# A change to a kernel

A Trainium2 kernel in Tile for eight cores. Each change is traced through the code before it is run; then its result is given, and at the end why.

## The inputs

From the reference program:

~~~python
D_MODEL = 1024
BATCH = 1
SEQ = 1024
DEPTH = 1
DEC_BATCH = 1
DEC_SEQ = 256
PAST_LEN = 128
GLA_HEADS = 4
GLA_DK = 64
GLA_DV = 128
GLA_GATE_RANK = 16
GLA_GATE_NORMALIZER = 16.0
GLA_CHUNK = 64
FNET_GROUPS = 4
FNET_GROUP_DIM = 128
PEER_HEADS = 8
PEER_NKEYS = 128
PEER_EXPERTS = PEER_NKEYS * PEER_NKEYS
PEER_QDIM = 256
PEER_TOPK = 16
PEER_TOKEN_BLOCK = 128
PLE_DIM = 256
LN_EPS = 1e-5
RMS_EPS = 1e-6
DEEPNORM_ALPHA = (2.0 * DEPTH) ** 0.25
DEEPNORM_BETA = (8.0 * DEPTH) ** -0.25
QK_WIDTH = GLA_HEADS * GLA_DK
V_WIDTH = GLA_HEADS * GLA_DV
F_WIDTH = FNET_GROUPS * FNET_GROUP_DIM
OFF_Q = 0
OFF_K = OFF_Q + QK_WIDTH
OFF_V = OFF_K + QK_WIDTH
OFF_R = OFF_V + V_WIDTH
OFF_AF = OFF_R + V_WIDTH
OFF_AB = OFF_AF + GLA_GATE_RANK
OFF_F = OFF_AB + GLA_GATE_RANK
IN_COLS = OFF_F + F_WIDTH
kernel_name = 'hybrid_gla_fnet_peer_encoder'
_drawn_inputs = setup_float32
def setup_float32(seed: int = 0) -> dict:
    key = jax.random.key(0)
    ks = jax.random.split(key, 27)
    f32 = jnp.float32
    nrm = lambda k, shape, scale: jax.random.normal(k, shape, f32) * scale
    d = D_MODEL
    return {
        'x_prompt': nrm(ks[0], (BATCH, SEQ, d), 1.0),
        'x_sample': nrm(ks[1], (DEC_BATCH, DEC_SEQ, d), 1.0),
        'p_prompt': nrm(ks[2], (DEPTH, BATCH, SEQ, PLE_DIM), 1.0),
        'p_sample': nrm(ks[3], (DEPTH, DEC_BATCH, DEC_SEQ, PLE_DIM), 1.0),
        'w_in': nrm(ks[4], (DEPTH, d, IN_COLS), d ** -0.5),
        'w_af2': nrm(ks[5], (DEPTH, GLA_GATE_RANK, QK_WIDTH), GLA_GATE_RANK ** -0.5),
        'b_af': nrm(ks[6], (DEPTH, QK_WIDTH), 0.1),
        'w_ab2': nrm(ks[7], (DEPTH, GLA_GATE_RANK, QK_WIDTH), GLA_GATE_RANK ** -0.5),
        'b_ab': nrm(ks[8], (DEPTH, QK_WIDTH), 0.1),
        'gla_norm_g': 1.0 + nrm(ks[9], (DEPTH, GLA_DV), 0.02),
        'w_ao': nrm(ks[10], (DEPTH, V_WIDTH, d), V_WIDTH ** -0.5),
        'w_fo': nrm(ks[11], (DEPTH, F_WIDTH, d), F_WIDTH ** -0.5),
        'w_mg': nrm(ks[12], (DEPTH, d, 2 * d), d ** -0.5),
        'b_mg': nrm(ks[13], (DEPTH, 2 * d), 0.02),
        'w_o': nrm(ks[14], (DEPTH, d, d), DEEPNORM_BETA * d ** -0.5),
        'ln1_g': 1.0 + nrm(ks[15], (DEPTH, d), 0.02),
        'ln1_b': nrm(ks[16], (DEPTH, d), 0.02),
        'w_pq': nrm(ks[17], (DEPTH, d, PEER_HEADS * PEER_QDIM), d ** -0.5),
        'peer_keys': nrm(ks[18], (DEPTH, PEER_HEADS, 2, PEER_NKEYS, PEER_QDIM // 2), (PEER_QDIM // 2) ** -0.5),
        'peer_u': nrm(ks[19], (DEPTH, PEER_EXPERTS, d), d ** -0.5),
        'peer_v': nrm(ks[20], (DEPTH, PEER_EXPERTS, d), DEEPNORM_BETA),
        'w_pg': nrm(ks[21], (DEPTH, d, d), d ** -0.5),
        'w_pe': nrm(ks[22], (DEPTH, PLE_DIM, d), DEEPNORM_BETA * PLE_DIM ** -0.5),
        'ln2_g': 1.0 + nrm(ks[23], (DEPTH, d), 0.02),
        'ln2_b': nrm(ks[24], (DEPTH, d), 0.02),
    }
def setup_float32(seed=0):
    import zlib
    import numpy as np
    out = dict(_drawn_inputs(seed))
    spreads = {}
    factors = {'b_af': 3.037,
     'b_ab': 3.08,
     'gla_norm_g': 3.555,
     'b_mg': 4.754,
     'ln2_g': 2.903,
     'ln2_b': 2.849}
    for name, (base, spread) in spreads.items():
        noise = np.random.default_rng([zlib.crc32(name.encode()), seed]).standard_normal(out[name].shape)
        drawn = base * np.exp(spread * noise) if base else spread * noise
        out[name] = jnp.asarray(drawn.astype(out[name].dtype))
    for name, factor in factors.items():
        out[name] = (out[name] * factor).astype(out[name].dtype)
    return out
def setup_inputs():
    return {k: jnp.asarray(v).astype(jnp.bfloat16) for k, v in setup_float32(0).items()}
~~~

## The kernel

This version passes the check below. Parts that the changes do not touch are left out, as marked.

~~~python
import numpy as np
import ml_dtypes
import concourse.bass as bass
from concourse import mybir
from concourse.kernels.custom_comms.mesh import (
    tile_mesh_allgather_device,
    tile_mesh_alltoall_device,
    tile_mesh_einops_device,
    tile_mesh_reducescatter_device,
)
BF = mybir.dt.bfloat16
F32 = mybir.dt.float32
I32 = mybir.dt.int32
ACT = mybir.ActivationFunctionType
OP = mybir.AluOpType
AX = mybir.AxisListType
ALPHA = 2.0 ** 0.25
GROUPS = [list(range(8))]
OFF_Q, OFF_K, OFF_V, OFF_R, OFF_A, OFF_F = 0, 256, 512, 1024, 1536, 1568
SEGS = [(0, 1, 16, 0), (1, 1, 8, 16), (2, 1, 5, 24), (3, 1, 4, 29), (4, 1, 3, 33), (5, 3, 2, 36), (8, 8, 1, 42)]
NC_ = 50
WARM = 32
def input_shard_spec():
    c = ("core_a", "core_b", "hbm")
    return {"peer_u": (None, c, None), "peer_v": (None, c, None)}
def _consts():
    bf = ml_dtypes.bfloat16
# ... lines 28 to 40 left out
    def dft(n, half):
        k = np.arange(n)
        out = []
        for d in range(2):
            tt = np.arange(half) if d == 0 else n - 1 - np.arange(half)
            a = 2 * np.pi * ((np.outer(tt, k)) % n) / n
            if n == 1024:
                m = np.concatenate([np.cos(a[:, 0:512]), -np.sin(a[:, 0:512]), np.cos(a[:, 512:514])], 1) / np.sqrt(n)
            else:
                m = np.concatenate([np.cos(a), -np.sin(a)], 1) / np.sqrt(n)
            out.append(m)
        return np.stack(out)
    return (c2.astype(bf), cst.astype(bf), dft(1024, 512).astype(bf), dft(256, 128).astype(bf))
def kernel(tc, ins, outs):
    nc = tc.nc
    V, S, G, T, SY = nc.vector, nc.scalar, nc.gpsimd, nc.tensor, nc.sync
# ... lines 57 to 61 left out
    ds_d = nc.inline_tensor(dsn, "k_ds")
    pid = nc.partition_id()
    hd = pid // 2
    dr = pid % 2
    DS = bass.ds
    from contextlib import ExitStack
    es = ExitStack()
    pool = es.enter_context(tc.tile_pool(name="pers", bufs=1))
    arena = es.enter_context(tc.tile_pool(name="arena", bufs=1))
    psp = es.enter_context(tc.psum_pool(name="ps", bufs=8))
    ET = mybir.EngineType
    es.enter_context(tc.manual_schedule(engines={ET.PE, ET.SP, ET.Activation}))
    KB = 1024
    def ps(shape=None, dt=F32):
        return psp.tile(shape or [128, 512], dt, tag="ps", name="ps")
    def sb(p, shape, dt, name):
        return p.tile(shape, dt, name=name, tag=name)
    def nbytes(shape, dt):
        n = 1
        for d_ in shape[1:]:
            n *= d_
        return n * mybir.dt.size(dt)
    def at(off, shape, dt, name, bufs=1):
        return arena.tile(shape, dt, name=name, tag=name, bufs=bufs, offset=int(off * KB))
    class Bump:
        def __init__(self, lo, hi):
            self.cur, self.hi = int(lo * KB), int(hi * KB)
        def __call__(self, shape, dt, name, bufs=1):
            n = (nbytes(shape, dt) + 31) // 32 * 32
            t = arena.tile(shape, dt, name=name, tag=name, bufs=bufs, offset=self.cur)
            self.cur += n * bufs
            assert self.cur <= self.hi, (name, self.cur, self.hi)
            return t
    c2 = sb(pool, [128, 256], BF, "c2")
    cst = sb(pool, [128, 768], BF, "cst")
# ... lines 97 to 99 left out
    def x_load(b):
        xb = at(58, [128, 1024], BF, "xb", bufs=10)
        if b < 8:
            src = ins["x_prompt"][0, DS(dr * ((7 - 2 * b) * 128) + b * 128, 128), :]
        else:
            src = ins["x_sample"][0, DS(dr * ((1 - 2 * (b - 8)) * 128) + (b - 8) * 128, 128), :]
        SY.dma_start(out=xb[:], in_=src)
        return xb
    xbs = [x_load(0)]
    SY.dma_start(out=c2[:], in_=c2_d[DS(dr, 1), :, :].rearrange("o p f -> (o p) f"))
    dm_n = np.zeros((2, 128, 2), np.float32)
    for d in range(2):
# ... lines 112 to 116 left out
    permd, mask = c2[:, 0:128], c2[:, 128:256]
    ident, rev, dftd, iota = cst[:, 0:128], cst[:, 128:256], cst[:, 256:512], cst[:, 512:640]
    b4_sb = cst[:, 640:768]
    identf = sb(pool, [128, 128], F32, "identf")
# ... lines 121 to 126 left out
    G.memset(epsr[:], 1e-6)
    epsl = sb(pool, [128, 1], F32, "epsl")
    G.memset(epsl[:], 1e-5 / (ALPHA * ALPHA))
    esc = sb(pool, [128, 1], F32, "esc")
    G.memset(esc[0:64, :], 1.0 / 16)
    G.memset(esc[64:128, :], -1.0 / 16)
    stg = sb(pool, [21, 128], BF, "stg")
    col = sb(pool, [128, 21], F32, "col")
    hbmg = sb(pool, [128, 2], F32, "hbmg")
    hglag = sb(pool, [128, 1], F32, "hglag")
    nbias = sb(pool, [128, 1], F32, "nbias")
    def column_params():
        stp = ps([128, 64], BF)
        T.transpose(stp[:, 0:21], stg[:, :], ident[0:21, 0:21])
        V.tensor_copy(out=col[:], in_=stp[:, 0:21])
        V.tensor_scalar_mul(hbmg[:], col[:, 0:2], 0.5)
        V.tensor_scalar_mul(hglag[:], col[:, 18:19], 0.5)
        V.tensor_sub(nbias[:], col[:, 19:20], col[:, 20:21])
        V.scalar_tensor_tensor(out=nbias[:], in0=nbias[:], scalar=dmk[:, 1:2], in1=col[:, 19:20], op0=OP.mult, op1=OP.subtract)
    rab = Bump(114, 143)
    xTo = rab([128, 8, 160], BF, "xTo")
    xaP = rab([128, 1024], BF, "xaP")
    xaS = rab([32, 1024], BF, "xaS")
    orP = rab([128, 8, 128], BF, "orP")
    orS = rab([32, 8, 128], BF, "orS")
    fr = rab([128, 8, 160], BF, "fr")
    osP = rab([128, 8, 128], BF, "osP")
    osS = rab([32, 8, 128], BF, "osS")
    fs = rab([128, 8, 160], BF, "fs")
    rab.cur += 4096
    kb = at(107, [128, 16, 128], BF, "kb")
    keysT = rab([128, 16, 128], BF, "keysT")
    pT = rab([128, 2, 160], BF, "pT")
    ppP = at(47, [128, 256], BF, "ppP")
    ppS = at(47.5, [32, 256], BF, "ppS")
    cp_rr = [0]
    def evac(out, in_):
        cp_rr[0] ^= 1
        if cp_rr[0]:
            V.tensor_copy(out=out, in_=in_)
        else:
            S.copy(out=out, in_=in_)
    ra = Bump(187, 202)
    xT = at(143, [128, 8, 1280], BF, "xT")
    wr = ins["w_in"][0, :, :].rearrange("(k p) c -> p k c", p=128)
    wqk = ra([128, 8, 128], BF, "wqk")
    wva = ra([128, 8, 160], BF, "wva")
    wf = ra([128, 8, 128], BF, "wf")
    wg2 = ra([128, 128], BF, "wg2")
    dfs = ra([128, 512], BF, "dfs")
    vt = ra([128, 10, 128], BF, "vt")
    ktok = ra([128, 10, 64], BF, "ktok")
    r54 = Bump(74, 88.5)
    fT = r54([128, 640], BF, "fT")
    Y = r54([128, 5, 256], BF, "Y")
    aT = r54([128, 1280], BF, "aT")
    wmgc = r54([128, 8, 256], BF, "wmgc")
    dfp = at(98, [128, 4, 1026], BF, "dfp")
    rs32 = Bump(32, 47)
    sp = rs32([128, 1280], F32, "sp")
    Ef = rs32([128, 1280], F32, "Ef")
    B = rs32([128, 10, 128], F32, "B")
    Bf = B[:].rearrange("p c t -> p (c t)")
    GRP = ((0, 512), (512, 512), (1024, 256))
    G.dma_start(out=wg2[0:16, 0:64], in_=ins["w_af2"][0, :, DS(hd * 64, 64)])
    G.dma_start(out=wg2[16:32, 0:64], in_=ins["w_ab2"][0, :, DS(hd * 64, 64)])
    G.dma_start(out=stg[19:20, 0:64], in_=ins["b_af"][:, DS(hd * 64, 64)])
    G.dma_start(out=stg[20:21, 0:64], in_=ins["b_ab"][:, DS(hd * 64, 64)])
    G.dma_start(out=stg[19:20, 64:128], in_=ins["b_af"][:, DS(hd * 64, 64)])
    G.dma_start(out=stg[20:21, 64:128], in_=ins["b_ab"][:, DS(hd * 64, 64)])
    S.dma_start(out=stg[2:10, :], in_=ins["ln1_g"][0, :].rearrange("(k p) -> k p", p=128))
    S.dma_start(out=stg[10:18, :], in_=ins["ln1_b"][0, :].rearrange("(k p) -> k p", p=128))
    S.dma_start(out=stg[18:19, :], in_=ins["gla_norm_g"][:, :])
    G.dma_start(out=stg[0:2, :], in_=ins["b_mg"][0, DS(pid * 256, 256)].rearrange("(k p) -> k p", p=128))
    def va_block(b):
        p = ps()
        for k in range(8):
            mm(p[:, 0:128], xT[:, k, b * 128:(b + 1) * 128], wva[:, k, 0:128], start=(k == 0), stop=(k == 7))
        S.copy(out=vt[:, b, :], in_=p[:, 0:128])
    def gate_rank(g):
        c0, n = GRP[g]
        p = ps()
        for k in range(8):
            q = k % 4
            mm(p[32 * q:32 * q + 32, 0:n], wva[:, k, 128:160], xT[:, k, c0:c0 + n], start=(k < 4), stop=(k > 3), tile_position=(0, 32 * q))
        V.tensor_scalar_mul(aT[:, c0:c0 + n], p[:, 0:n], dmk[:, 0:1])
    def gate_group(g):
        c0, n = GRP[g]
        p = ps()
        mm(p[:, 0:n], wg2[:], aT[:, c0:c0 + n], start=True, stop=True)
        S.activation(out=sp[:, c0:c0 + n], in_=p[:, 0:n], func=ACT.Softplus, scale=-1.0, bias=nbias[:])
    def gate_scan(g):
        c0, n = GRP[g]
        V.tensor_tensor_scan(out=Bf[:, c0:c0 + n], data0=ones[:].to_broadcast([128, n]), data1=sp[:, c0:c0 + n],
                             initial=(Bf[:, c0 - 1:c0] if g == 1 else 0.0), op0=OP.mult, op1=OP.add)
        b0, nb = c0 // 128, n // 128
        (V if g == 2 else G).tensor_tensor(out=Ef[:, c0:c0 + n].rearrange("p (c t) -> p c t", c=nb), in0=B[:, b0:b0 + nb, 63:64].to_broadcast([128, nb, 128]),
                        in1=B[:, b0:b0 + nb, :], op=OP.subtract)
    qkp = []
    def qk_mm(g):
        c0, n = GRP[g]
        p = ps()
        for k in range(8):
            mm(p[:, 0:n], wqk[:, k, :], xT[:, k, c0:c0 + n], start=(k == 0), stop=(k == 7))
        qkp.append(p)
    SY.dma_start(out=wva[:, :, 0:128], in_=wr[:, :, DS(hd * 128 + OFF_V, 128)])
    warm0 = sb(pool, [128, 1], F32, "warm0")
    S.activation(out=warm0[:], in_=wrm[:, 0:1], func=ACT.Softplus)
# ... lines 235 to 239 left out
    for b in range(10):
        if b:
            xbs.append(x_load(b))
        xb = xbs[b]
        if b == 2:
            SY.dma_start(out=wva[:, :, 128:160], in_=wr[:, :, OFF_A:OFF_A + 32])
            SY.dma_start(out=dmk[:], in_=dm_d[DS(dr, 1), :, :].rearrange("o p f -> (o p) f"))
        if b == 3:
            SY.dma_start(out=cst[:], in_=cst_d[:, :])
        if b == 6:
            SY.dma_start(out=wqk[:, :, 0:64], in_=wr[:, :, DS(hd * 64 + OFF_Q, 64)])
            SY.dma_start(out=wqk[:, :, 64:128], in_=wr[:, :, DS(hd * 64 + OFF_K, 64)])
        pt = ps([128, 8, 128], BF)
        for k in range(8):
            T.transpose(pt[:, k, :], xb[:, k * 128:(k + 1) * 128], permd)
        (S.copy if b in (1, 3, 5, 8) else V.tensor_copy)(out=xT[:, :, b * 128:(b + 1) * 128], in_=pt[:])
        if 0 < b < 4:
            va_block(b - 1)
        elif b > 4:
            va_block(b - 2)
        if b == 4:
            V.tensor_copy(out=identf[:], in_=ident)
            V.tensor_copy(out=iotai[:], in_=iota)
            column_params()
            gate_rank(0)
            V.tensor_copy(out=wg2[0:32, 64:128], in_=wg2[0:32, 0:64])
            for q in range(1, 4):
                V.tensor_copy(out=wg2[32 * q:32 * q + 32, :], in_=wg2[0:32, :])
        if b == 8:
            gate_rank(1)
    gate_rank(2)
    gate_group(0)
    gate_scan(0)
    gate_group(1)
    va_block(8)
    gate_group(2)
    for g in (1, 2):
        gate_scan(g)
    va_block(9)
    for g in range(3):
        qk_mm(g)
    order_a.close()
    SY.dma_start(out=wf[:], in_=wr[:, :, DS(hd * 128 + OFF_F, 128)])
    SY.dma_start(out=dfp[:], in_=dp_d[DS(dr, 1), :, :].rearrange("o (b p) f -> p (o b) f", p=128))
    SY.dma_start(out=dfs[:], in_=ds_d[DS(dr, 1), :, :].rearrange("o p f -> (o p) f"))
    SY.dma_start(out=xaP[:], in_=ins["x_prompt"][0, DS(pid * 128, 128), :])
    SY.dma_start(out=xaS[:], in_=ins["x_sample"][0, DS(pid * 32, 32), :])
    def u_load(b):
        ub = at(163, [128, 1024], BF, "ub2", bufs=5) if 10 <= b < 15 else at(48, [128, 1024], BF, "ub", bufs=5)
        SY.dma_start(out=ub[:], in_=ins["peer_u"][0, b * 128:(b + 1) * 128, :])
        return ub
    ubs = [u_load(b) for b in range(5)]
    SY.dma_start(out=kb[:], in_=ins["peer_keys"][0].rearrange("h p k c -> (h p k) c").rearrange("(q i) c -> q i c", i=16))
    SY.dma_start(out=ppP[:], in_=ins["p_prompt"][0, 0, DS(pid * 128, 128), :])
    SY.dma_start(out=ppS[:], in_=ins["p_sample"][0, 0, DS(pid * 32, 32), :])
    SY.dma_start(out=wmgc[:], in_=ins["w_mg"][0, :, DS(pid * 256, 256)].rearrange("(k p) c -> p k c", p=128))
    wrr = at(58, [128, 8, 512], BF, "wrr")
    SY.dma_start(out=wrr[:], in_=ins["w_in"][0, :, OFF_R:OFF_R + 512].rearrange("(k p) c -> p k c", p=128))
    wfo = at(66, [128, 4, 1024], BF, "wfo")
    SY.dma_start(out=wfo[:], in_=ins["w_fo"][0, :, :].rearrange("(k p) c -> p k c", p=128))
    wao = at(90, [128, 4, 1024], BF, "wao")
    SY.dma_start(out=wao[:], in_=ins["w_ao"][0, :, :].rearrange("(k p) c -> p k c", p=128))
    uT = at(0, [128, 8, 2048], BF, "uT")
    def u_tr(b, ub):
        p = ps([128, 8, 128], BF)
        for k in range(8):
            T.transpose(p[:, k, :], ub[:, k * 128:(k + 1) * 128], ident)
        return p
    def u_transpose(b, ub, e):
        u_evac(b, u_tr(b, ub), e)
    def u_evac(b, p, e):
        if e:
            V.tensor_copy(out=uT[:, :, b * 128:(b + 1) * 128], in_=p[:])
        else:
            S.copy(out=uT[:, :, b * 128:(b + 1) * 128], in_=p[:])
    for (c0, n) in GRP:
        S.activation(out=Ef[:, c0:c0 + n], in_=Ef[:, c0:c0 + n], func=ACT.Exp, scale=esc[:])
    gam = sb(pool, [64, 10], F32, "gam")
    V.tensor_sub(gam[:, 0:9], B[0:64, 0:9, 63], B[0:64, 1:10, 63])
    S.activation(out=gam[:, 0:9], in_=gam[:, 0:9], func=ACT.Exp, scale=1.0 / 16)
    rx = Bump(163, 171)
    fp = [ps(), ps()]
    for (c0, n, p) in ((0, 512, fp[0]), (1024, 128, fp[1])):
        for k in range(8):
            mm(p[:, 0:n], wf[:, k, :], xT[:, k, c0:c0 + n], start=(k == 0), stop=(k == 7))
    qk = rx([128, 1280], BF, "qk")
    k0 = rx([64, 1280], BF, "k0")
    for g in range(3):
        c0, n = GRP[g]
        p = qkp[g]
        V.tensor_mul(qk[:, c0:c0 + n], p[:, 0:n], Ef[:, c0:c0 + n])
        S.copy(out=k0[:, c0:c0 + n], in_=qk[64:128, c0:c0 + n])
    rd = Bump(171, 187)
    sc = rd([128, 10, 128], BF, "sc")
    Tb = rd([64, 10, 128], BF, "Tb")
    Vs = rd([64, 10, 128], F32, "Vs")
    for (b0, nb) in ((0, 4), (4, 4), (8, 2)):
        p = ps([128, 4, 64], BF)
        for c in range(nb):
            T.transpose(p[:, c, :], k0[:, (b0 + c) * 128:(b0 + c + 1) * 128], ident[0:64, 0:64])
        S.copy(out=ktok[:, b0:b0 + nb, :], in_=p[:, 0:nb, :])
        p = ps()
        for c in range(nb):
            cc = b0 + c
            mm(p[:, c * 128:(c + 1) * 128], k0[:, cc * 128:(cc + 1) * 128], qk[0:64, cc * 128:(cc + 1) * 128], start=True, stop=True)
        V.scalar_tensor_tensor(out=sc[:, b0:b0 + nb, :], in0=p[:, 0:nb * 128].rearrange("p (c t) -> p c t", c=nb), scalar=3.0e38,
                               in1=mask.unsqueeze(1).to_broadcast([128, nb, 128]), op0=OP.min, op1=OP.mult)
    for (b0, cl) in ((0, range(0, 4)), (4, range(4, 7)), (8, range(8, 9))):
        p = ps()
# ... lines 349 to 351 left out
        for c in cl:
            j = c - b0
            if c in (0, 8):
                V.tensor_copy(out=Vs[:, c, :], in_=p[0:64, j * 128:(j + 1) * 128])
            else:
                V.scalar_tensor_tensor(out=Vs[:, c, :], in0=Vs[:, c - 1, :], scalar=gam[:, c - 1:c], in1=p[0:64, j * 128:(j + 1) * 128],
                                       op0=OP.mult, op1=OP.add)
# ... lines 359 to 361 left out
    for b in range(5):
        p = ps()
        mm(p[:, 0:256], fT[:, b * 128:(b + 1) * 128], dftd, start=True, stop=True)
        S.copy(out=Y[:, b, :], in_=p[:, 0:256])
    pc, pn = ps(), ps()
    pn1 = ps([128, 2], F32)
    for b in range(4):
        mm(pc[:], Y[:, b, 0:128], dfp[:, b, 0:512], start=(b == 0), stop=(b == 3))
        mm(pn1[:], Y[:, b, 0:128], dfp[:, b, 1024:1026], start=(b == 0), stop=(b == 3))
    for b in range(4):
        mm(pn[:], Y[:, b, 128:256], dfp[:, b, 512:1024], start=(b == 0), stop=(b == 3))
    dcs = r54([128, 512], F32, "dcs")
    S.copy(out=dcs[:], in_=pc[:])
    dns = r54([128, 512], F32, "dns")
    S.copy(out=dns[:], in_=pn[:])
    V.tensor_add(fs[:, 0:4, 0:128], dcs[:].rearrange("p (s t) -> p s t", s=4), dns[:].rearrange("p (s t) -> p s t", s=4))
    for s_ in range(5, 8):
        hi = 1024 - 128 * s_
        G.tensor_sub(fs[:, s_, 0:128], dcs[:, hi:hi - 128:-1], dns[:, hi:hi - 128:-1])
    G.tensor_sub(fs[:, 4, 1:128], dcs[:, 511:384:-1], dns[:, 511:384:-1])
    V.tensor_copy(out=fs[:, 4, 0:1], in_=pn1[:, 0:1])
    p = ps()
    for cs in range(2):
        mm(p[:, 0:256], Y[:, 4, cs * 128:(cs + 1) * 128], dfs[:, cs * 256:(cs + 1) * 256], start=(cs == 0), stop=(cs == 1))
    evac(fs[:, :, 128:160], p[:, 0:256].rearrange("p (s t) -> p s t", s=8))
    tile_mesh_alltoall_device(tc, fr[:], fs[:], replica_groups=GROUPS)
    wo = at(98, [128, 8, 1024], BF, "wo")
    SY.dma_start(out=wo[:], in_=ins["w_o"][0, :, :].rearrange("(k p) c -> p k c", p=128))
    keys_v = keysT[:].rearrange("c g (k i) -> c i g k", i=16)
    def keys_transpose(q):
        p = ps([128, 8, 128], BF)
        for k in range(8):
            T.transpose(p[:, k, :], kb[:, 8 * q + k, :], ident)
        for k in range(8):
            (V.tensor_copy if k % 2 else S.copy)(out=keys_v[:, 8 * q + k, :, :], in_=p[:, k, :].rearrange("c (g k) -> c g k", k=8))
    def p_transpose():
        p = ps([128, 2, 160], BF)
        for k in range(2):
            T.transpose(p[:, k, 0:128], ppP[:, k * 128:(k + 1) * 128], ident)
        for k in range(2):
            T.transpose(p[:, k, 128:160], ppS[:, k * 128:(k + 1) * 128], ident[0:32, 0:32])
        S.copy(out=pT[:], in_=p[:])
    def x_transpose(q):
        p = ps([128, 4, 160], BF)
        for k in range(4):
            kk = 4 * q + k
            T.transpose(p[:, k, 0:128], xaP[:, kk * 128:(kk + 1) * 128], ident)
        for k in range(4):
            kk = 4 * q + k
            T.transpose(p[:, k, 128:160], xaS[:, kk * 128:(kk + 1) * 128], ident[0:32, 0:32])
        S.copy(out=xTo[:, 4 * q:4 * q + 4, :], in_=p[:])
    for c0 in (0, 4):
        po = [ps() for _ in range(4)]
        for c in range(c0, c0 + 4):
            mm(po[c - c0][:, 0:128], sc[:, c, :], vt[:, c, :], start=True, stop=(c == 0))
        for c in range(max(c0, 1), c0 + 4):
            mm(po[c - c0][:, 0:128], qk[0:64, c * 128:(c + 1) * 128], Tb[:, c, :], start=False, stop=True)
        for c in range(c0, c0 + 4):
            V.tensor_copy(out=osP[:, DS(dr * (7 - 2 * c) + c, 1), :], in_=po[c - c0][:, 0:128].unsqueeze(1))
        if c0 == 0:
            for c in range(4):
                u_transpose(c, ubs[c], c % 2)
    tile_mesh_alltoall_device(tc, orP[:], osP[:], replica_groups=GROUPS)
    u_transpose(4, ubs[4], 0)
    for q in range(2):
        x_transpose(q)
    keys_transpose(0)
    for c in (8, 9):
        po = [ps() for _ in range(4)]
        for u in range(4):
            mm(po[u][0:32, 0:128], sc[:, c, u * 32:u * 32 + 32], vt[:, c, :], start=True, stop=(c == 8))
        if c == 9:
            for u in range(4):
                mm(po[u][0:32, 0:128], qk[0:64, c * 128 + u * 32:c * 128 + u * 32 + 32], Tb[:, 9, :], start=False, stop=True)
        for u in range(4):
            t = 4 * (c - 8) + u
            V.tensor_copy(out=osS[:, DS(dr * (7 - 2 * t) + t, 1), :], in_=po[u][0:32, 0:128].unsqueeze(1))
    tile_mesh_alltoall_device(tc, orS[:], osS[:], replica_groups=GROUPS)
    keys_transpose(1)
    p_transpose()
    rh = Bump(32, 47)
    hT = rh([128, 8, 160], BF, "hT")
    zT = rh([128, 8, 160], F32, "zT")
    ubs += [u_load(b) for b in range(5, 10)]
    rb = Bump(173, 202)
    M3 = ((0, 3), (3, 3), (6, 2))
    order_b = ExitStack()
    order_b.enter_context(tc.manual_schedule(engines={ET.DVE}))
    rg = Bump(163, 173)
    gst = rg([128, 2, 1280], BF, "gst")
    gsd = rg([128, 8, 2, 160], BF, "gsd")
    for (c0, n) in GRP:
        for m in range(2):
            p = ps()
            for k in range(8):
                mm(p[:, 0:n], wmgc[:, k, m * 128:(m + 1) * 128], xT[:, k, c0:c0 + n], start=(k == 0), stop=(k == 7))
            S.activation(out=gst[:, m, c0:c0 + n], in_=p[:, 0:n], func=ACT.Tanh, scale=0.5, bias=hbmg[:, m:m + 1])
        if c0 < 1024:
            for b in range(c0 // 128, (c0 + n) // 128):
                V.tensor_copy(out=gsd[:, DS(dr * (7 - 2 * b) + b, 1), :, 0:128], in_=gst[:, :, b * 128:(b + 1) * 128].unsqueeze(1))
        else:
            for u in range(8):
                V.tensor_copy(out=gsd[:, DS(dr * (7 - 2 * u) + u, 1), :, 128:160], in_=gst[:, :, 1024 + u * 32:1056 + u * 32].unsqueeze(1))
    rx2 = Bump(143, 163)
    gr2 = rx2([128, 8, 2, 160], BF, "gr2")
    tile_mesh_alltoall_device(tc, gr2[:].rearrange("p r j t -> p r (j t)"), gsd[:].rearrange("p r j t -> p r (j t)"), replica_groups=GROUPS)
    wpq = []
    for q in range(4):
        wpq.append(at(58 + 8 * q, [128, 8, 512], BF, f"wpq{q}"))
    for q in (2,):
        SY.dma_start(out=wpq[q][:], in_=ins["w_pq"][0, :, q * 512:(q + 1) * 512].rearrange("(k p) c -> p k c", p=128))
    ubs += [u_load(b) for b in range(10, 15)]
    frs = rb([128, 4, 160], BF, "frs")
    V.tensor_add(frs[:], fr[:, 0::2, :], fr[:, 1::2, :])
    warm = sb(pool, [128, 1], F32, "warm")
    S.activation(out=warm[:], in_=ones[:], func=ACT.Ln)
    aoT = rb([128, 4, 160], BF, "aoT")
    osq, ot, rr, op_ = [], [], [], []
    for q in range(2):
        p = ps([128, 2, 160], F32)
        for j in range(2):
            h = 2 * q + j
            mm(p[:, j, 0:128], orP[:, 2 * h, :], ident, start=True, stop=False)
            mm(p[:, j, 0:128], orP[:, 2 * h + 1, :], rev, start=False, stop=True)
        for j in range(2):
            h = 2 * q + j
            mm(p[:, j, 128:160], orS[:, 2 * h, :], ident[0:32, 0:32], start=True, stop=False)
            mm(p[:, j, 128:160], orS[:, 2 * h + 1, :], rev[0:32, 96:128], start=False, stop=True)
        osq.append(rb([128, 2, 160], BF, f"osq{q}"))
        S.activation(out=osq[q][:], in_=p[:], func=ACT.Square)
        op_.append(p)
    srT = [rb([128, 2, 160], F32, f"srT{q}") for q in range(2)]
    pr = []
    for q in range(2):
        p = ps([128, 2, 160], F32)
        for h in range(2):
            for k in range(8):
                mm(p[:, h, :], wrr[:, k, (2 * q + h) * 128:(2 * q + h + 1) * 128], xTo[:, k, :], start=(k == 0), stop=(k == 7))
        pr.append(p)
        if q == 0:
            for q2 in range(2):
                p2 = ps([128, 2, 160], F32)
                mm(p2[:], onesb[:], osq[q2][:], start=True, stop=True)
                rr.append(rb([128, 2, 160], F32, f"rr{q2}"))
                S.activation(out=rr[q2][:], in_=p2[:], func=ACT.Ln, scale=1.0 / 128, bias=epsr[:])
    for q in range(2):
        S.activation(out=rr[q][:], in_=rr[q][:], func=ACT.Exp, scale=-0.5)
    for q in range(2):
        S.activation(out=srT[q][:], in_=pr[q][:], func=ACT.Tanh, scale=0.5)
        V.scalar_tensor_tensor(out=srT[q][:], in0=srT[q][:], scalar=1.0, in1=pr[q][:], op0=OP.add, op1=OP.mult)
        ot.append(rb([128, 2, 160], F32, f"ot{q}"))
        V.scalar_tensor_tensor(out=ot[q][:], in0=op_[q][:], scalar=hglag[:], in1=srT[q][:], op0=OP.mult, op1=OP.mult)
        V.tensor_mul(aoT[:, 2 * q:2 * q + 2, :], ot[q][:], rr[q][:])
    def gated(out, r, p):
        if r % 2:
            V.scalar_tensor_tensor(out=out[:, :, 0:128], in0=gr2[:, r, :, 127::-1], scalar=1.0, in1=p[:, :, 0:128], op0=OP.add, op1=OP.mult)
            V.scalar_tensor_tensor(out=out[:, :, 128:160], in0=gr2[:, r, :, 159:127:-1], scalar=1.0, in1=p[:, :, 128:160], op0=OP.add, op1=OP.mult)
        else:
            V.scalar_tensor_tensor(out=out, in0=gr2[:, r, :, :], scalar=1.0, in1=p[:], op0=OP.add, op1=OP.mult)
    bf2 = rb([128, 8, 160], F32, "bf2")
    for r in range(4):
        p = ps([128, 2, 160], F32)
        for j in range(2):
            m = 2 * r + j
            for k in range(4):
                mm(p[:, j, :], wfo[:, k, m * 128:(m + 1) * 128], frs[:, k, :], start=(k == 0), stop=(k == 3))
        gated(bf2[:, 2 * r:2 * r + 2, :], 4 + r, p)
    for b in range(5, 9):
        u_transpose(b, ubs[b], b < 7)
    for q in (0, 1, 3):
        SY.dma_start(out=wpq[q][:], in_=ins["w_pq"][0, :, q * 512:(q + 1) * 512].rearrange("(k p) c -> p k c", p=128))
        if q == 1:
            ubs.append(u_load(15))
    S.activation(out=warm[:], in_=ones[:], func=ACT.Sqrt)
    mg = rb([128, 8, 160], BF, "mg")
    for r in range(4):
        p = ps([128, 2, 160], F32)
        for j in range(2):
            m = 2 * r + j
            for k in range(4):
                mm(p[:, j, :], wao[:, k, m * 128:(m + 1) * 128], aoT[:, k, :], start=(k == 0), stop=(k == 3))
        t1 = rx2([128, 2, 160], F32, f"t1_{r}")
        gated(t1[:], r, p)
        (V if r > 1 else G).tensor_tensor(out=mg[:, 2 * r:2 * r + 2, :], in0=t1[:], in1=bf2[:, 2 * r:2 * r + 2, :], op=OP.add)
    for b in (9, 10):
        u_transpose(b, ubs[b], 0)
    wpe = at(90, [128, 2, 1024], BF, "wpe")
    SY.dma_start(out=wpe[:], in_=ins["w_pe"][0, :, :].rearrange("(k p) c -> p k c", p=128))
    zb = rb([128, 8, 160], BF, "zb")
    zq = rb([128, 8, 160], BF, "zq")
    for (m0, nm_) in M3:
        p = ps([128, 3, 160], F32)
        for m in range(m0, m0 + nm_):
            for k in range(8):
                mm(p[:, m - m0, :], wo[:, k, m * 128:(m + 1) * 128], mg[:, k, :], start=(k == 0), stop=(k == 7))
        ms = slice(m0, m0 + nm_)
        V.scalar_tensor_tensor(out=zT[:, ms, :], in0=p[:, 0:nm_, :], scalar=0.5 / ALPHA, in1=xTo[:, ms, :], op0=OP.mult, op1=OP.add)
        S.activation(out=zq[:, ms, :], in_=zT[:, ms, :], func=ACT.Square)
        V.tensor_copy(out=zb[:, ms, :], in_=zT[:, ms, :])
    p1 = ps([128, 160], F32)
    p2 = ps([128, 160], F32)
    for ks in (range(0, 6), range(6, 8)):
        for (p, zz) in ((p1, zb), (p2, zq)):
            for k in ks:
                mm(p[:], onesb[:], zz[:, k, :], start=(k == 0), stop=(k == 7))
    up = [u_tr(b, ubs[b]) for b in range(11, 16)]
    base = {"P": at(130, [128, 1024], F32, "baseP"), "S": at(134, [128, 256], F32, "baseS")}
    pe_ = [ps(), ps(), ps([128, 256], F32)]
    for hf in range(2):
        for k in range(2):
            mm(pe_[hf][:], pT[:, k, 0:128], wpe[:, k, hf * 512:hf * 512 + 512], start=(k == 0), stop=(k == 1))
    for k in range(2):
        for q in range(4):
            mm(pe_[2][32 * q:32 * q + 32, :], pT[:, k, 128:160], wpe[:, k, 256 * q:256 * q + 256], start=(k == 0), stop=(k == 1), tile_position=(0, 32 * q))
    mean = rb([128, 160], F32, "mean")
    V.tensor_scalar_mul(mean[:], p1[:], 1.0 / 1024)
    var = rb([128, 160], F32, "var")
    V.tensor_mul(var[:], mean[:], mean[:])
    V.scalar_tensor_tensor(out=var[:], in0=p2[:], scalar=1.0 / 1024, in1=var[:], op0=OP.mult, op1=OP.subtract)
    V.tensor_scalar(out=var[:], in0=var[:], scalar1=0.0, scalar2=1e-5 / (ALPHA * ALPHA), op0=OP.max, op1=OP.add)
    S.activation(out=var[:], in_=var[:], func=ACT.Sqrt)
    def norm(k0_, nk, e, stat, op):
        zs = zT[:, k0_:k0_ + nk, :]
        e.tensor_tensor(out=zs, in0=zs, in1=stat[:].unsqueeze(1).to_broadcast([128, nk, 160]), op=op)
    norm(6, 2, G, mean, OP.subtract)
    norm(3, 3, G, mean, OP.subtract)
    norm(0, 3, V, mean, OP.subtract)
    V.reciprocal(out=var[:], in_=var[:])
# ... lines 590 to 592 left out
    for b in (11, 12):
        u_evac(b, up[b - 11], 0)
    for kk in range(8):
        if kk % 2:
            S.activation(out=hT[:, kk, :], in_=zT[:, kk, :], func=ACT.Identity, scale=col[:, 2 + kk:3 + kk], bias=col[:, 10 + kk:11 + kk])
        else:
            e = G if kk == 6 else V
            e.tensor_scalar(out=hT[:, kk, :], in0=zT[:, kk, :], scalar1=col[:, 2 + kk:3 + kk], scalar2=col[:, 10 + kk:11 + kk], op0=OP.mult, op1=OP.add)
    for b in (13, 14, 15):
        u_evac(b, up[b - 11], 1)
    for hf in range(2):
        S.copy(out=base["P"][:, hf * 512:hf * 512 + 512], in_=pe_[hf][:])
    S.copy(out=base["S"][:], in_=pe_[2][:])
    order_b.close()
    hall = at(143, [128, 8, 8, 160], BF, "hall")
    tile_mesh_allgather_device(tc, hall[:], hT[:], "R p k t -> S p R k t", replica_groups=GROUPS)
    wpg = at(98, [128, 8, 1024], BF, "wpg")
    SY.dma_start(out=wpg[:], in_=ins["w_pg"][0, :, :].rearrange("(k p) c -> p k c", p=128))
    sk = at(163, [128, 20, 128], I32, "sk")
    rq = Bump(173, 183)
    qhi = rq([128, 16, 160], BF, "qhi")
    qlo = rq([128, 16, 160], BF, "qlo")
    iob = iotai[:].unsqueeze(1).to_broadcast([128, 4, 128])
    def pack(q, p):
        V.scalar_tensor_tensor(out=sk[:, 4 * q:4 * q + 4, :], in0=p[:].bitcast(I32).rearrange("p (u k) -> p u k", u=4), scalar=-128,
                               in1=iob, op0=OP.bitwise_and, op1=OP.bitwise_or)
    def scores(q):
        p = ps()
        for u in range(4):
            m = 4 * q + u
            mm(p[:, u * 128:(u + 1) * 128], qhi[:, m, 0:128], keysT[:, m, :], start=True, stop=False)
            mm(p[:, u * 128:(u + 1) * 128], qlo[:, m, 0:128], keysT[:, m, :], start=False, stop=True)
        pack(q, p)
    for q in range(4):
        for u in range(4):
            m = 4 * q + u
            p = ps()
            for k in range(8):
                mm(p[:, 0:160], wpq[q][:, k, u * 128:(u + 1) * 128], hT[:, k, :], start=(k == 0), stop=(k == 7))
            S.copy(out=qhi[:, m, :], in_=p[:, 0:160])
            V.tensor_sub(qlo[:, m, :], p[:, 0:160], qhi[:, m, :])
            if q and u == 0:
# ... lines 635 to 637 left out
    for qd in range(4):
        for u in range(4):
            m = 4 * qd + u
            o = p[32 * qd:32 * qd + 32, u * 128:(u + 1) * 128]
            mm(o, qhi[:, m, 128:160], keysT[:, m, :], start=True, stop=False, tile_position=(0, 32 * qd))
            mm(o, qlo[:, m, 128:160], keysT[:, m, :], start=False, stop=True, tile_position=(0, 32 * qd))
    pack(4, p)
    rl = Bump(122, 130)
    ph = ps([128, 8, 128], BF)
    for k in range(8):
        T.transpose(ph[:, k, :], hT[:, k, 0:128], ident)
    phf = ph[:].rearrange("p k d -> p (k d)")
    for hf in range(2):
# ... lines 651 to 655 left out
        S.activation(out=tg[:], in_=p[:], func=ACT.Tanh, scale=0.5)
        V.scalar_tensor_tensor(out=tg[:], in0=tg[:], scalar=1.0, in1=base["P"][:, sl], op0=OP.add, op1=OP.mult)
        V.scalar_tensor_tensor(out=base["P"][:, sl], in0=tg[:], scalar=0.5 / ALPHA, in1=phf[:, sl], op0=OP.mult, op1=OP.add)
# ... lines 659 to 662 left out
    for k in range(2):
        for q in range(4):
            mm(p3[32 * q:32 * q + 32, k * 128:(k + 1) * 128], hT[:, 2 * q + k, 128:160], ident, start=True, stop=True, tile_position=(0, 32 * q))
    tg = rl([128, 256], F32, "tgS")
    S.activation(out=tg[:], in_=p[:], func=ACT.Tanh, scale=0.5)
    V.scalar_tensor_tensor(out=tg[:], in0=tg[:], scalar=1.0, in1=base["S"][:], op0=OP.add, op1=OP.mult)
    V.scalar_tensor_tensor(out=base["S"][:], in0=tg[:], scalar=0.5 / ALPHA, in1=p3[:], op0=OP.mult, op1=OP.add)
    ent = at(48, [128, 3, 160], F32, "ent")
    gAs = [at(58, [128, 16, 4, 8, 16], BF, "gA0"), at(74, [128, 16, 4, 8, 16], BF, "gA1"), at(90, [128, 16, 2, 8, 16], BF, "gA2")]
    CK = ((0, 64), (64, 64), (128, 32))
    def u_group(ck, i):
        t0, n = CK[ck]
        p = ps([128, 8, n], F32)
        for k in range(8):
            mm(p[:], uT[:, k, i * 128:(i + 1) * 128], hall[:, :, k, t0:t0 + n], start=(k == 0), stop=(k == 7))
        S.activation(out=gAs[ck][:, i, :, :, :].rearrange("p j r t -> p r j t"),
                     in_=p[:].rearrange("p r (j t) -> p r j t", t=16), func=ACT.Gelu)
# ... lines 680 to 685 left out
    def top16(dst, src, tmp, fill=-3.0e38):
        V.max(out=dst[:, 0:8], in_=src)
        V.match_replace(out=tmp, in_to_replace=dst[:, 0:8], in_values=src, imm_value=fill)
        V.max(out=dst[:, 8:16], in_=tmp)
# ... lines 690 to 692 left out
    V.tensor_scalar(out=ixi[:], in0=vt_[:].bitcast(I32), scalar1=127, scalar2=None, op0=OP.bitwise_and)
    ixf = rs_([128, 20, 16], F32, "ixf")
    V.tensor_copy(out=ixf[:], in_=ixi[:])
# ... lines 696 to 698 left out
    for (dst, srct, e) in ((cand, vt_, V), (code, ixf, G)):
        s1, s2 = srct[:, 0::2, :], srct[:, 1::2, :]
        for (a0, na, nb, off) in SEGS:
# ... lines 702 to 704 left out
            elif na == 1:
                i0, i1 = s1[:, :, a0:a0 + 1].to_broadcast([128, 10, nb]), s2[:, :, 0:nb]
            else:
                o = o.rearrange("p h (a b) -> p h a b", a=na)
                i0 = s1[:, :, a0:a0 + na].unsqueeze(3).to_broadcast([128, 10, na, nb])
                i1 = s2[:, :, 0:nb].unsqueeze(2).to_broadcast([128, 10, na, nb])
            e.tensor_tensor(out=o, in0=i0, in1=i1, op=OP.add)
    tv = rs_([128, 10, 16], F32, "tv")
# ... lines 713 to 715 left out
    V.tensor_tensor(out=msk[:], in0=cand[:], in1=tv[:, :, 15:16].to_broadcast([128, 10, NC_]), op=OP.is_ge)
    ex = rs_([128, 10, NC_], F32, "ex")
    V.tensor_tensor(out=ex[:], in0=cand[:], in1=tv[:, :, 0:1].to_broadcast([128, 10, NC_]), op=OP.subtract)
    S.activation(out=ex[:], in_=ex[:], func=ACT.Exp)
# ... lines 720 to 722 left out
    Z = sb(pool, [128, 10], F32, "Z")
    V.tensor_reduce(out=Z[:], in_=ex[:], axis=AX.X, op=OP.add)
    rz = sb(pool, [128, 10], F32, "rz")
    V.reciprocal(out=rz[:], in_=Z[:])
    exi = rs_([128, 10, NC_], I32, "exi")
    V.tensor_scalar(out=exi[:], in0=ex[:], scalar1=1023.0, scalar2=None, op0=OP.mult)
    key = rs_([128, 10, NC_], F32, "key")
    V.scalar_tensor_tensor(out=key[:], in0=code[:], scalar=1024.0, in1=exi[:], op0=OP.mult, op1=OP.add)
# ... lines 731 to 736 left out
    V.tensor_copy(out=ki[:], in_=kv[:])
    iwj = rk2([128, 3, 10, 16], F32, "iwj")
    kt = rk2([128, 3, 10, 16], I32, "kt")
    V.tensor_scalar(out=kt[:, 0], in0=ki[:], scalar1=17, scalar2=None, op0=OP.logical_shift_right)
    V.tensor_scalar(out=kt[:, 1], in0=ki[:], scalar1=10, scalar2=127, op0=OP.logical_shift_right, op1=OP.bitwise_and)
    V.tensor_scalar(out=kt[:, 2], in0=ki[:], scalar1=1023, scalar2=None, op0=OP.bitwise_and)
    V.tensor_copy(out=iwj[:, 0:2], in_=kt[:, 0:2])
    V.scalar_tensor_tensor(out=iwj[:, 2], in0=kt[:, 2], scalar=1.0 / 1023.0, in1=rz[:].unsqueeze(2).to_broadcast([128, 10, 16]),
                           op0=OP.mult, op1=OP.mult)
    for i in range(8, 12):
# ... lines 747 to 750 left out
    V.tensor_copy(out=ent[:, :, 0:128], in_=p[:])
# ... lines 752 to 755 left out
        V.tensor_copy(out=ent[32 * qd:32 * qd + 32, :, 128:160], in_=p[:, :, 32 * qd:32 * qd + 32])
# ... lines 757 to 760 left out
    def g_quad(c, q):
        if q == 0:
            gss.append(at(98, [128, 8, 16, 32], BF, "gs", bufs=2))
            grs.append(at(114, [128, 8, 16, 32], BF, "gr", bufs=2))
        gs = gss[c]
# ... lines 766 to 773 left out
        S.copy(out=gs[:, :, :, q * 4:q * 4 + 4].rearrange("p s i t -> p t (s i)"), in_=p[:])
    def g_send(c):
        tile_mesh_alltoall_device(tc, grs[c][:].rearrange("p r i t -> p r (i t)"), gss[c][:].rearrange("p s i t -> p s (i t)"), replica_groups=GROUPS)
    def g_mul(c):
        for jj in range(2):
            ga = gAs[c // 2][:, :, 2 * (c % 2) + jj, :, :]
            V.tensor_mul(ga, ga, grs[c][:, :, :, jj * 16:jj * 16 + 16].rearrange("p r i t -> p i r t"))
# ... lines 781 to 798 left out
        SY.dma_start(out=vv[:, 4 * q:4 * q + 4, :], in_=ins["peer_v"][0, q * 512:(q + 1) * 512, :].rearrange("(i p) d -> p i d", p=128))
# ... lines 800 to 806 left out
        SY.dma_start(out=bc2[q::4, 0, :], in_=ins["ln2_g"][0:1, q * 256:(q + 1) * 256].to_broadcast([32, 256]))
        SY.dma_start(out=bc2[q::4, 1, :], in_=ins["ln2_b"][0:1, q * 256:(q + 1) * 256].to_broadcast([32, 256]))
    yq = rf([128, 5, 256], BF, "yq")
    ones4 = sb(pool, [128, 128], F32, "ones4")
    V.tensor_copy(out=ones4[:], in_=b4_sb)
    zsq = rf([128, 256], BF, "zsq")
    fin = {}
    H_ALL = slice(0, 128)
    def finish_stats(s_, y, ph=H_ALL):
        z = rf([128, 256], F32, f"z2_{s_}")
        mv = sb(pool, [128, 2], F32, f"mv2_{s_}")
        V.scalar_tensor_tensor(out=z[ph, :], in0=y, scalar=1.0 / ALPHA, in1=baseq[ph, min(s_, 4), :], op0=OP.mult, op1=OP.add, accum_out=mv[ph, 0:1])
        S.activation(out=zsq[ph, :], in_=z[ph, :], func=ACT.Square, accum_out=mv[ph, 1:2])
        fin[s_] = (z, mv)
    def finish_mean(s_, ph=H_ALL):
        z, mv = fin[s_]
        pm = ps([128, 2], F32)
        mm(pm[ph, :], ones4[ph, ph], mv[ph, :], start=True, stop=True)
        fin[s_] = (z, pm)
# ... lines 826 to 830 left out
        V.scalar_tensor_tensor(out=mq[ph, 2:3], in0=mq[ph, 0:1], scalar=mq[ph, 0:1], in1=mq[ph, 1:2], op0=OP.mult, op1=OP.subtract)
        V.tensor_scalar(out=mq[ph, 2:3], in0=mq[ph, 2:3], scalar1=0.0, scalar2=-1.0, op0=OP.min, op1=OP.mult)
        S.activation(out=mq[ph, 3:4], in_=mq[ph, 2:3], func=ACT.Sqrt, bias=epsl[ph, :])
        V.scalar_tensor_tensor(out=z[ph, :], in0=z[ph, :], scalar=mq[ph, 0:1], in1=bc2[ph, 0, :], op0=OP.subtract, op1=OP.mult)
        V.reciprocal(out=mq[ph, 3:4], in_=mq[ph, 3:4])
        ob = rf([128, 256], BF, f"ob{s_}")
        V.scalar_tensor_tensor(out=ob[ph, :], in0=z[ph, :], scalar=mq[ph, 3:4], in1=bc2[ph, 1, :], op0=OP.mult, op1=OP.add)
        def send():
            oa = oas[s_ % 3]
            tile_mesh_einops_device(tc, oa[ph, :, :], ob[ph, :], repeat="R p f -> S p R f", replica_groups=GROUPS, stream="out")
            if s_ < 4:
                ov = outs[0][0, :, :].rearrange("(r p) f -> r p f", p=128)[:, 32 * s_:32 * s_ + 32, :]
            else:
                ov = outs[1][0, :, :].rearrange("(r p) f -> r p f", p=32)[:, ph.start // 4:ph.stop // 4, :]
            SY.dma_start(out=ov.rearrange("r t (q f) -> (t q) r f", q=4), in_=oa[ph, :, :])
# ... lines 846 to 848 left out
    S.activation(out=warm2[:], in_=ones[:], func=ACT.Sqrt)
    order_f = ExitStack()
    order_f.enter_context(tc.manual_schedule(engines={ET.DVE}))
    def values(j, i, c0, n, p):
        mm(p[:, 0:n], gAs[j // 4][:, i, j % 4, :, :].rearrange("p r t -> p (r t)"), vv[:, i, c0:c0 + n],
           start=(i == 0), stop=(i == 15))
# ... lines 855 to 867 left out
        V.tensor_copy(out=ys[:, 0:512], in_=pp[0][:])
        S.copy(out=ys[:, 512:1024], in_=pp[1][:])
# ... lines 870 to 875 left out
        for (c0, n) in ((0, 512), (512, 256), (768, 256)):
# ... lines 877 to 893 left out
    py = ps([128, 256], F32)
# ... lines 895 to 902 left out
~~~

## The check

Each version is built for the chip and then run in the instruction-level simulator with its race detector on. The run must end, and the outputs must be finite and agree with the reference within bounds. A version can fail by a data race, a semaphore race, a deadlock, NaN or inf, wrong values, a read of memory that it has not written, or a refusal by the build. The simulator fills memory that was never written with NaN and refuses most reads of bytes that still belong to an earlier tile. Tile gives a tile its slot at its first write; tiles of one tag take their slots in the order in which the code first writes them, while other ready work may be reordered; a deadlock over slots is found when the kernel is built.

## Change 1, to the kernel above

~~~diff
--- before.py
+++ after.py
@@ -145,20 +145,15 @@
         V.scalar_tensor_tensor(out=nbias[:], in0=nbias[:], scalar=dmk[:, 1:2], in1=col[:, 19:20], op0=OP.mult, op1=OP.subtract)
     rab = Bump(114, 143)
     xTo = rab([128, 8, 160], BF, "xTo")
-    xaP = rab([128, 1024], BF, "xaP")
-    xaS = rab([32, 1024], BF, "xaS")
     orP = rab([128, 8, 128], BF, "orP")
     orS = rab([32, 8, 128], BF, "orS")
     fr = rab([128, 8, 160], BF, "fr")
     osP = rab([128, 8, 128], BF, "osP")
     osS = rab([32, 8, 128], BF, "osS")
     fs = rab([128, 8, 160], BF, "fs")
-    rab.cur += 4096
-    kb = at(107, [128, 16, 128], BF, "kb")
+    rab.cur += 8192
     keysT = rab([128, 16, 128], BF, "keysT")
     pT = rab([128, 2, 160], BF, "pT")
-    ppP = at(47, [128, 256], BF, "ppP")
-    ppS = at(47.5, [32, 256], BF, "ppS")
     cp_rr = [0]
     def evac(out, in_):
         cp_rr[0] ^= 1
@@ -282,16 +277,14 @@
     SY.dma_start(out=wf[:], in_=wr[:, :, DS(hd * 128 + OFF_F, 128)])
     SY.dma_start(out=dfp[:], in_=dp_d[DS(dr, 1), :, :].rearrange("o (b p) f -> p (o b) f", p=128))
     SY.dma_start(out=dfs[:], in_=ds_d[DS(dr, 1), :, :].rearrange("o p f -> (o p) f"))
-    SY.dma_start(out=xaP[:], in_=ins["x_prompt"][0, DS(pid * 128, 128), :])
-    SY.dma_start(out=xaS[:], in_=ins["x_sample"][0, DS(pid * 32, 32), :])
-    def u_load(b):
-        ub = at(163, [128, 1024], BF, "ub2", bufs=5) if 10 <= b < 15 else at(48, [128, 1024], BF, "ub", bufs=5)
-        SY.dma_start(out=ub[:], in_=ins["peer_u"][0, b * 128:(b + 1) * 128, :])
-        return ub
-    ubs = [u_load(b) for b in range(5)]
-    SY.dma_start(out=kb[:], in_=ins["peer_keys"][0].rearrange("h p k c -> (h p k) c").rearrange("(q i) c -> q i c", i=16))
-    SY.dma_start(out=ppP[:], in_=ins["p_prompt"][0, 0, DS(pid * 128, 128), :])
-    SY.dma_start(out=ppS[:], in_=ins["p_sample"][0, 0, DS(pid * 32, 32), :])
+    uT = at(0, [128, 8, 2048], BF, "uT")
+    for (r0, nr) in ((0, 512), (512, 512), (1024, 384)):
+        SY.dma_start_transpose(out=uT[:, :, r0:r0 + nr], in_=ins["peer_u"][0, r0:r0 + nr, :])
+    SY.dma_start_transpose(out=xTo[:, :, 0:128], in_=ins["x_prompt"][0, DS(pid * 128, 128), :])
+    SY.dma_start_transpose(out=xTo[:, :, 128:160], in_=ins["x_sample"][0, DS(pid * 32, 32), :])
+    SY.dma_start_transpose(out=keysT[:].rearrange("c g k -> c (g k)").unsqueeze(1), in_=ins["peer_keys"][0].rearrange("h p k c -> (h p k) c"))
+    SY.dma_start_transpose(out=pT[:, :, 0:128], in_=ins["p_prompt"][0, 0, DS(pid * 128, 128), :])
+    SY.dma_start_transpose(out=pT[:, :, 128:160], in_=ins["p_sample"][0, 0, DS(pid * 32, 32), :])
     SY.dma_start(out=wmgc[:], in_=ins["w_mg"][0, :, DS(pid * 256, 256)].rearrange("(k p) c -> p k c", p=128))
     wrr = at(58, [128, 8, 512], BF, "wrr")
     SY.dma_start(out=wrr[:], in_=ins["w_in"][0, :, OFF_R:OFF_R + 512].rearrange("(k p) c -> p k c", p=128))
@@ -299,14 +292,15 @@
     SY.dma_start(out=wfo[:], in_=ins["w_fo"][0, :, :].rearrange("(k p) c -> p k c", p=128))
     wao = at(90, [128, 4, 1024], BF, "wao")
     SY.dma_start(out=wao[:], in_=ins["w_ao"][0, :, :].rearrange("(k p) c -> p k c", p=128))
-    uT = at(0, [128, 8, 2048], BF, "uT")
+    def u_load(b):
+        ub = at(48, [128, 1024], BF, "ub", bufs=5)
+        SY.dma_start(out=ub[:], in_=ins["peer_u"][0, b * 128:(b + 1) * 128, :])
+        return ub
     def u_tr(b, ub):
         p = ps([128, 8, 128], BF)
         for k in range(8):
             T.transpose(p[:, k, :], ub[:, k * 128:(k + 1) * 128], ident)
         return p
-    def u_transpose(b, ub, e):
-        u_evac(b, u_tr(b, ub), e)
     def u_evac(b, p, e):
         if e:
             V.tensor_copy(out=uT[:, :, b * 128:(b + 1) * 128], in_=p[:])
@@ -387,29 +381,6 @@
     tile_mesh_alltoall_device(tc, fr[:], fs[:], replica_groups=GROUPS)
     wo = at(98, [128, 8, 1024], BF, "wo")
     SY.dma_start(out=wo[:], in_=ins["w_o"][0, :, :].rearrange("(k p) c -> p k c", p=128))
-    keys_v = keysT[:].rearrange("c g (k i) -> c i g k", i=16)
-    def keys_transpose(q):
-        p = ps([128, 8, 128], BF)
-        for k in range(8):
-            T.transpose(p[:, k, :], kb[:, 8 * q + k, :], ident)
-        for k in range(8):
-            (V.tensor_copy if k % 2 else S.copy)(out=keys_v[:, 8 * q + k, :, :], in_=p[:, k, :].rearrange("c (g k) -> c g k", k=8))
-    def p_transpose():
-        p = ps([128, 2, 160], BF)
-        for k in range(2):
-            T.transpose(p[:, k, 0:128], ppP[:, k * 128:(k + 1) * 128], ident)
-        for k in range(2):
-            T.transpose(p[:, k, 128:160], ppS[:, k * 128:(k + 1) * 128], ident[0:32, 0:32])
-        S.copy(out=pT[:], in_=p[:])
-    def x_transpose(q):
-        p = ps([128, 4, 160], BF)
-        for k in range(4):
-            kk = 4 * q + k
-            T.transpose(p[:, k, 0:128], xaP[:, kk * 128:(kk + 1) * 128], ident)
-        for k in range(4):
-            kk = 4 * q + k
-            T.transpose(p[:, k, 128:160], xaS[:, kk * 128:(kk + 1) * 128], ident[0:32, 0:32])
-        S.copy(out=xTo[:, 4 * q:4 * q + 4, :], in_=p[:])
     for c0 in (0, 4):
         po = [ps() for _ in range(4)]
         for c in range(c0, c0 + 4):
@@ -418,14 +389,7 @@
             mm(po[c - c0][:, 0:128], qk[0:64, c * 128:(c + 1) * 128], Tb[:, c, :], start=False, stop=True)
         for c in range(c0, c0 + 4):
             V.tensor_copy(out=osP[:, DS(dr * (7 - 2 * c) + c, 1), :], in_=po[c - c0][:, 0:128].unsqueeze(1))
-        if c0 == 0:
-            for c in range(4):
-                u_transpose(c, ubs[c], c % 2)
     tile_mesh_alltoall_device(tc, orP[:], osP[:], replica_groups=GROUPS)
-    u_transpose(4, ubs[4], 0)
-    for q in range(2):
-        x_transpose(q)
-    keys_transpose(0)
     for c in (8, 9):
         po = [ps() for _ in range(4)]
         for u in range(4):
@@ -437,12 +401,10 @@
             t = 4 * (c - 8) + u
             V.tensor_copy(out=osS[:, DS(dr * (7 - 2 * t) + t, 1), :], in_=po[u][0:32, 0:128].unsqueeze(1))
     tile_mesh_alltoall_device(tc, orS[:], osS[:], replica_groups=GROUPS)
-    keys_transpose(1)
-    p_transpose()
     rh = Bump(32, 47)
     hT = rh([128, 8, 160], BF, "hT")
     zT = rh([128, 8, 160], F32, "zT")
-    ubs += [u_load(b) for b in range(5, 10)]
+    ubs = {b: u_load(b) for b in range(11, 16)}
     rb = Bump(173, 202)
     M3 = ((0, 3), (3, 3), (6, 2))
     order_b = ExitStack()
@@ -470,7 +432,6 @@
         wpq.append(at(58 + 8 * q, [128, 8, 512], BF, f"wpq{q}"))
     for q in (2,):
         SY.dma_start(out=wpq[q][:], in_=ins["w_pq"][0, :, q * 512:(q + 1) * 512].rearrange("(k p) c -> p k c", p=128))
-    ubs += [u_load(b) for b in range(10, 15)]
     frs = rb([128, 4, 160], BF, "frs")
     V.tensor_add(frs[:], fr[:, 0::2, :], fr[:, 1::2, :])
     warm = sb(pool, [128, 1], F32, "warm")
@@ -526,12 +487,8 @@
             for k in range(4):
                 mm(p[:, j, :], wfo[:, k, m * 128:(m + 1) * 128], frs[:, k, :], start=(k == 0), stop=(k == 3))
         gated(bf2[:, 2 * r:2 * r + 2, :], 4 + r, p)
-    for b in range(5, 9):
-        u_transpose(b, ubs[b], b < 7)
     for q in (0, 1, 3):
         SY.dma_start(out=wpq[q][:], in_=ins["w_pq"][0, :, q * 512:(q + 1) * 512].rearrange("(k p) c -> p k c", p=128))
-        if q == 1:
-            ubs.append(u_load(15))
     S.activation(out=warm[:], in_=ones[:], func=ACT.Sqrt)
     mg = rb([128, 8, 160], BF, "mg")
     for r in range(4):
@@ -543,8 +500,6 @@
         t1 = rx2([128, 2, 160], F32, f"t1_{r}")
         gated(t1[:], r, p)
         (V if r > 1 else G).tensor_tensor(out=mg[:, 2 * r:2 * r + 2, :], in0=t1[:], in1=bf2[:, 2 * r:2 * r + 2, :], op=OP.add)
-    for b in (9, 10):
-        u_transpose(b, ubs[b], 0)
     wpe = at(90, [128, 2, 1024], BF, "wpe")
     SY.dma_start(out=wpe[:], in_=ins["w_pe"][0, :, :].rearrange("(k p) c -> p k c", p=128))
     zb = rb([128, 8, 160], BF, "zb")
~~~

### Trace

1. Hunks, in order.
   - Allocation: `xaP`, `xaS`, `kb`, `ppP` and `ppS` go; `rab.cur += 4096` becomes 8192.
   - SP loads: `uT` is created earlier and gets three transposing DMAs (rows 0-1407). `xTo` and `pT` get two each, `keysT` one.
   - `u_load` loses tag "ub2" and moves down; `u_transpose` goes.
   - `keys_transpose`, `p_transpose` and `x_transpose` go with their calls, each with its PSUM tile of tag "ps".
   - `ubs` becomes a dict for blocks 11-15, loaded after the `orS` exchange. The other loads and transposes of blocks 0-10 go.

2. Do the `rab` addresses still fit? Old bytes up to `fs`: 2560+2048+2048+2048+2048+2560+2048+2048+2560 = 19968, plus 4096 = 24064. New: 2560+2048+2048+2560+2048+2048+2560 = 15872, plus 8192 = 24064. `keysT` stays at 24064 and ends at 28160; `pT` ends at 28800, below 29696. The exchange tiles slide down by 4096. In the range 114-143 KiB, `orP` starts at 2560, `fr` at 6656 and `fs` at 13312. Later tenants are `rl` (8192-16384), `baseP` (16384-20480), `baseS` and `gr` (0-16384). The arena tracks all of them by overlap, and they come after the reads of the exchange tiles. All cores move alike, so peers agree on addresses.

3. Who writes `uT` columns? The transposes cover 0-511, 512-1023 and 1024-1407, and 1408 = 11*128. `up = [u_tr(b, ubs[b]) for b in range(11, 16)]` keeps its dict keys 11 to 15, and `u_evac` writes columns 1408-2047 for b = 11, 12, then 13, 14, 15. Nothing in `u_group`'s range is unwritten.

4. Is the layout the same? The old path put `ub[:, k*128:(k+1)*128]` transposed into `uT[:, k, rows]`: element [p,k,r] is peer_u[r, 128k+p]. The new destination [128, 8, nr] against a source [nr, 1024] is the natural blocked transpose: column 128k+p goes to partition p, block k. `xTo[:, :, 0:128]` and `[:, :, 128:160]` match `x_transpose`; `pT` has two blocks for 256 columns. The exact block order of a 3-D output is not stated by the Trainium skill, so a small doubt stays.

5. `keysT` needs a check because of its old shuffle. Old: `kb` has row q*16+i at partition q, slot i; `keys_v` sends q = g*8+k to column g*128 + k*16 + i, which equals the source row. New: `c (g k)` is filled with row g*128+k at column g*128+k, and `unsqueeze(1)` gives one block for 128 columns. The same element lands in the same place.

6. Are the operands legal? The Trainium skill, on DMA and descriptors, limits the transpose to SP or ACT, 2-byte data, an SBUF destination, a partition dim in multiples of 16 and 32-byte alignment. All eight are on `SY` with bf16. The row counts are 512, 512, 384, 128, 32, 2048, 128 and 32, all multiples of 16; the column counts are multiples of 128. Destination pitches are 4096 bytes for `uT` and 320 = 10*32 for `xTo` and `pT`; the offset of column 128 is 256 bytes. Bases 114 KiB, 24064 = 752*32 and 28160 = 880*32 relative to it are aligned. The `DS(pid * 128, 128)` offset sits on the DRAM side; the page states no ban on a register offset there, and a builder limit cannot be excluded from the lines.

7. Can transposes corrupt each other? The page warns about two descriptor streams in flight; here only `SY` issues transposes. Ordering of a transpose before its readers (`wrr` matmuls on `xTo`, `scores` on `keysT`, `pe_` on `pT`) comes from Tile's dependency on each tile, hence a completion wait, not from queue order.

8. Do transposes meet the mesh exchanges? The hang page describes cycles of remote writes with transposes in flight on the cores involved. The first printed exchange, `tile_mesh_alltoall_device(tc, fr[:], fs[:], ...)`, is traced after all eight transposes, and Tile orders transposes against remote-DMA sends. A core's data send then follows its own transposes, and no transpose waits on an exchange: their inputs are kernel inputs and their destinations have no printed earlier tenant. No wait cycle between cores forms. Early ready signals of the helper are not printed, so their timing is not judged.

9. Slots of tag "ub": five bufs at 48-58 KiB, five loads, 5*2048 = 10240 bytes, so none waits for another's release. The old `ppP` at 47 and `ppS` at 47.5 are gone. `ent` at 48 comes after `u_tr` reads. "ub2" at 163 leaves `rg` and `sk` with fewer predecessors.

10. `wo` at 98-114 used to wait for `kb` (107-111) to be read; that tenant is gone and only `dfp` (8208 bytes from 98) remains, read before by the `pc`, `pn` matmuls. SP stalls less.

11. PSUM: eight slots of "ps". Removed tiles only drop first writes. The tight place is unchanged: `p1`, `p2`, five `up`, then three `pe_` make ten, and `pe_[1]` and `pe_[2]` need the slots of `p1` and `p2`. These are freed by `V.tensor_scalar_mul(mean...)` and the `var` line, which wait on no later PE work. In the `po` loops, four tiles per trip are drained by the `osP` and `osS` copies, so `po` for c = 8 takes slots freed by c0 = 0. No cycle.

12. Dangling names: `ubs` as a list is not appended to in the remaining printed code, and `u_transpose`, `keys_v`, `kb`, `xaP` have no remaining printed reader. `u_evac` and `u_tr` are still defined before `up`. `ident` is still loaded through `cst` for the remaining PE transposes.

13. Weighing: coverage, addresses, slots and operand rules agree with the old data. The riskiest new access is the strided `uT[:, :, r0:r0+nr]` transpose. Its use in `u_group` is closed by Tile's dependency on `uT`, and its layout by the element match in step 4, but for the small doubt on the block order left there. The other remaining doubts are a builder rule on transposes and their meeting with the mesh traffic. The forecast is a pass.

Verdict before the run: it passes the check (chance of passing: 70 in 100).

### Result

The version passed the check.

## Why change 1 passed

A near version deadlocked:

~~~text
concourse.bass_interp.DeadlockException: Deadlock detected!
Tile baseP_1187 (needed by I-1231, InstTensorCopy from kernel.py::559) is waiting for a slot of tag 'baseP' (without tag= or offset=, a tile's tag is its name) of pool 'arena' (bufs=1); live tiles on the bytes of that tag's free slots: keysT_145.
If tiles on the same bytes must be live at the same time, give one of them other bytes, for example with offset= or a larger ring window.
Core 0, ins I-1232, InstTensorCopy from kernel.py::559 deadlocked waiting for instruction I-1231, InstTensorCopy from kernel.py::559 to start in instruction I-1232
[cut]
~~~

From that version to this one:

~~~diff
--- before.py
+++ after.py
@@ -152,5 +152,5 @@
     osS = rab([32, 8, 128], BF, "osS")
     fs = rab([128, 8, 160], BF, "fs")
-    rab.cur += 4096
+    rab.cur += 8192
     keysT = rab([128, 16, 128], BF, "keysT")
     pT = rab([128, 2, 160], BF, "pT")
~~~

The place most easily broken is the address of `keysT`. Removing `xaP` and `xaS` takes 4096 bytes out of `rab`, so the padding before `keysT` has to grow by as much to keep its place. `rab.cur += 8192` does that: 15872 + 8192 = 24064 bytes above 114 KiB, the old place, 137.5 to 141.5 KiB. `baseP` (130 to 134) and `baseS` (134 to 135) stay clear of it.

The near version kept `rab.cur += 4096`. `keysT` then lay at 133.5 to 137.5 KiB, over the last 512 bytes of `baseP` and all of `baseS`. Its message names this pair: `baseP` waits for a slot while `keysT_145` is live.

The waiting copies I-1231 and I-1232 are the two passes of the one line `S.copy(out=base["P"]...` in its `hf` loop: the message gives both the same line 559, and I-1231 needs `baseP`. The last reads of `keysT` come later, in `scores` and the matmuls before `pack(4, p)`. They need `qhi`, written by `S.copy` behind those copies on Activation, an engine under `manual_schedule`. So the release could not come first.

The deciding rule, from the message, is that tiles on the same bytes cannot be live together. The order that closes the cycle comes from the code.

The rest also holds in the run: the transposes cover rows 0 to 1407, and `ub` blocks 11 to 15 the remaining 640.

The trace in hindsight. The forecast was right. Step 2 decided it: it recounted both sums to 24064, found that `keysT` "stays", and put `baseP` at 16384-20480, below it. It did not draw the comparison between these two tiles, nor see that the padding is what prevents a cycle.

Step 9 is false in '"ub2" at 163 leaves `rg` and `sk` with fewer predecessors': blocks 10 to 14 were loaded into "ub2" after the `gst` and `gsd` writes, so for `rg` it was a successor. Only `sk` loses a predecessor.

The pass settles, for the build and simulator, the block order left open in step 4, the register offset in step 6 and the early mesh signals in step 8. On a chip, transposes beside remote writes are not run.

To carry over. When tiles are removed from a bump allocator over shared bytes, recompute the address of each tile that stays and compare it with fixed-offset tiles first written before its last read, on engines held in program order.
